# A change to a kernel

A Trainium2 kernel in raw Bass. Each change is traced through the code before it is run; then its result is given, and at the end why.

## The inputs

From the reference program:

~~~python
D_MODEL = 2048
BATCH = 1
SEQ = 256
DEPTH = 1
D_MIX = D_MODEL
HG_DK = 128
HG_DV = 128
HG_WIDTH = D_MIX // 2
HG_HEADS = HG_WIDTH // HG_DV
HG_QK = HG_HEADS * HG_DK
GDN_DK = 128
GDN_DV = 128
GDN_WIDTH = D_MIX - HG_WIDTH
GDN_HEADS = GDN_WIDTH // GDN_DV
GDN_QK = GDN_HEADS * GDN_DK
CONV_K = 4
CHUNK = 64
D_FF = 4 * D_MODEL
N_MOD = 6
EPS = 1e-6
HG_COLS = 2 * HG_QK + 2 * HG_WIDTH
GDN_CONV_CH = 2 * GDN_QK + GDN_WIDTH
GDN_COLS = GDN_CONV_CH + GDN_WIDTH + 2 * GDN_HEADS
IN_COLS = HG_COLS + GDN_COLS
HEAD_DIM = 64
Q_BLOCK = 128
RMS_EPS = 1e-6
MASK_VALUE = -1e30
ALIBI_MAX_EXP = 8.0
FOX_HEADS = 7
NSA_HEADS = 8
NSA_KV_GROUPS = 2
NSA_CMP_LEN = 32
NSA_CMP_STRIDE = 16
NSA_SEL_BLOCK = 64
NSA_TOP_N = 16
NSA_WINDOW = 512
NSA_FORCE_SCORE = 1e4
DIL_CONFIGS = ((128, 1), (512, 4), (2048, 16))
DIL_HEADS_PER_GROUP = 3
DIL_HEADS = DIL_HEADS_PER_GROUP * len(DIL_CONFIGS)
DIFF_HEADS = 4
DIFF_QK_DIM = 64
DIFF_V_DIM = 2 * DIFF_QK_DIM
NSA_KV = NSA_KV_GROUPS * HEAD_DIM
def setup_inputs(seed=0):
    out = dict(first_inputs(seed))
    for name, value in second_inputs(seed + 1).items():
        if name != "x":
            out[name + "_2"] = value
    return out
def setup_inputs(seed=0):
    import zlib
    import numpy as np
    out = dict(_drawn_inputs(seed))
    spreads = {}
    factors = {'post_mix_norm': 3.46,
     'pre_ffn_norm': 3.545,
     'post_ffn_norm': 3.823,
     'hg_norm': 4.441,
     'gdn_norm': 5.573,
     'ada_b_2': 2.953,
     'norm_mix_g_2': 8.0,
     'norm_ffn_g_2': 8.0,
     'fox_f_bias_2': 40.287,
     'nsa_cmp_pos_2': 7.829,
     'diff_lambda_2': 6.421,
     'diff_subln_g_2': 49.244,
     'final_norm_g_2': 21.22}
    for name, (base, spread) in spreads.items():
        noise = np.random.default_rng([zlib.crc32(name.encode()), seed]).standard_normal(out[name].shape)
        drawn = base * np.exp(spread * noise) if base else spread * noise
        out[name] = __import__('jax').numpy.asarray(drawn.astype(out[name].dtype))
    for name, factor in factors.items():
        out[name] = (out[name] * factor).astype(out[name].dtype)
    return out
~~~

## The kernel

This version passes the check below. Parts that the changes do not touch are left out, as marked.

~~~python
from contextlib import ExitStack
import numpy as np
import concourse.bass as bass
from concourse import mybir
ALU = mybir.AluOpType
ACT = mybir.ActivationFunctionType
AX = mybir.AxisListType
F32 = mybir.dt.float32
F32R = mybir.dt.float32r
I32 = mybir.dt.int32
P = 128
SEQ = 256
TT = SEQ // P
D = 2048
KT = D // P
NMOD = 6 * KT
# ... lines 17 to 20 left out
KG = 4
CW = 512
NT = CW // P
HH = 8
HP = P // 2
LEVELS = [64, 32, 16, 8, 4, 2, 1]
HQ, HF, HI, HG, GQ, GK, GV, GG = range(0, 64, 8)
# ... lines 28 to 55 left out
        self.source, self.unit, self.turns, self.first = source, unit, turns, first
# ... lines 57 to 65 left out
def refill(sp, core, stream, i, q):
    src = stream.source(i, q)
    ring = core.rows_ring if stream.by_rows else core.ring
    slot, rows = q % RING, src.shape[1] // HALVES
    if isinstance(i, int):
        slot = (stream.first + stream.unit * i + q) % RING
    for half in range(HALVES):
        if not isinstance(i, int):
            sp.wait_ge(core.used, i * (HALVES * stream.unit) + (HALVES * (stream.first + q - RING) + half + 1))
        elif stream.first + stream.unit * i + q >= RING:
            sp.wait_ge(core.used, HALVES * (stream.first + stream.unit * i + q - RING) + half + 1)
        at = slice(half * rows, (half + 1) * rows)
        sp.dma_start(ring[:, slot, at, 0:src.shape[2]], src[:, at, :]).then_inc(core.landed[slot][half], 16)
# ... lines 79 to 81 left out
def load_rest(sp, core, stream):
    if stream.unit % RING == 0:
        with sp.Fori(0, stream.turns - 1) as i:
            for q in range(RING, stream.unit):
                refill(sp, core, stream, i, q)
            for q in range(RING):
                refill(sp, core, stream, i + 1, q)
        for q in range(RING, stream.unit):
            refill(sp, core, stream, stream.turns - 1, q)
    else:
        for g in range(RING, stream.groups):
            refill(sp, core, stream, g // stream.unit, g % stream.unit)
def level_mask(nc, core, pool, mask, low, n):
    L = LEVELS[n]
# ... lines 96 to 106 left out
AK = 2
ASLOTS = 4
FIRST_ASLOTS = 10
IN_1_ASLOTS = 2
AGROUPS = KT // AK
ADA_BANK = 7
def ada_column(which, chunk):
    return NMOD * which + NT * chunk
def add_bias(nc, core, which, chunk, chunks, bank=ADA_BANK):
# ... lines 116 to 118 left out
    return nc.vector.tensor_tensor(core.mod[:, which, at:at + n], core.ps[:, bank, sums:sums + n],
                                   core.cols[:, bias:bias + n], ALU.add)
FOLD = 32
def fold_rows(nc, core, bank, column, rows):
    chunks = rows.shape[1]
    parts = rows.rearrange("p c (t g) -> p (c t) g", g=P // FOLD)
    for g in range(P // FOLD):
        ins = nc.tensor.matmul(core.ps[FOLD * g:FOLD * (g + 1), bank, column:column + NT * chunks], core.fold[:],
                               parts[:, :, g], start=True, stop=True, skip_group_check=True)
    return ins
class Ada:
    def __init__(self, ctx, nc, core, parts, turns, slots=ASLOTS, ring=None, acc=None, folded=True, rows=None):
        self.slots, self.landed, self.folded = slots, core.ada_landed[slots], folded
        self.nc, self.core, self.turns = nc, core, turns
        self.parts = [(w.rearrange("(g k p) n -> p g k n", p=P, k=AK), which, chunk0, stride)
                      for w, which, chunk0, stride in parts]
        self.per_turn = len(parts)
        self.per_slot = self.per_turn * AGROUPS // slots
        self.landed0, self.chunks0 = core.ada_landed_n[slots], core.ada_chunks
        core.ada_landed_n[slots] += turns * self.per_slot
        core.ada_chunks += turns * self.per_turn
# ... lines 140 to 145 stand in the diff
            self.rows = (rows if rows is not None else
                         sb(f"ada_rows_{self.chunks0}", [P, turns * self.per_turn, NT * P // FOLD]))
            self.groups, at = [], 0
            for which in sorted({which for _, which, _, _ in self.parts}):
                firsts = [chunk0 for _, of, chunk0, _ in self.parts if of == which]
                self.groups.append((which, min(firsts), len(firsts) * turns, at))
                at += len(firsts) * turns
    def row(self, i, c):
# ... lines 154 to 156 left out
    def load(self, queue, i, q):
        w, _, chunk0, stride = self.parts[q // AGROUPS]
        queue.dma_start(self.ring[:, q % self.slots], w[:, q % AGROUPS, :, bass.ds((i * stride + chunk0) * CW, CW)]
                       ).then_inc(self.landed[q % self.slots], 16)
    def load_when_free(self, queue, i, q):
        steps = KT * self.per_turn
        queue.wait_ge(self.core.ada_steps, i * steps + (KT * self.chunks0 + AK * (q - self.slots + 1)))
        self.load(queue, i, q)
    def first_loads(self, queue):
        for q in range(self.slots):
            self.load(queue, 0, q)
    def other_loads(self, queue):
        n = self.per_turn * AGROUPS
        for load in range(self.slots, self.turns * n):
            self.load_when_free(queue, load // n, load % n)
    def multiply(self, dve, i):
        for s in range(self.per_turn * KT):
            self.step(dve, i, s)
    def step(self, dve, i, s):
        nc, core, n = self.nc, self.core, self.per_turn
        c, k = s // KT, s % KT
        which = self.parts[c][1]
        if s == 0:
            if self.folded:
# ... lines 181 to 192 stand in the diff
        else:
            dve.wait_ge(core.ada_steps, i * (KT * n) + (KT * (self.chunks0 + c) + k - 1))
            ins = nc.vector.scalar_tensor_tensor(out=acc, in0=w, scalar=number, in1=acc, op0=ALU.mult,
                                                 op1=ALU.add)
# ... lines 197 to 212 stand in the diff
        _, which, chunk0, stride = self.parts[c]
# ... lines 214 to 220 stand in the diff
        for c in range(self.per_turn):
            self.sum_part(pe, i, c)
    def sum_rows(self, pe):
        nc, core, chunks = self.nc, self.core, self.turns * self.per_turn
        pe.wait_ge(core.ada_sums_ready, self.chunks0 + chunks)
        for which, first, n, at in self.groups:
            ins = fold_rows(nc, core, ADA_BANK, ada_column(which, first), self.rows[:, at:at + n, :])
        ins.then_inc(core.ada_sums_taken, chunks)
    def add_biases(self, dve):
        dve.wait_ge(self.core.ada_sums_taken, self.chunks0 + self.turns * self.per_turn + 1)
        if self.folded:
            for which, first, n, _ in self.groups:
                add_bias(self.nc, self.core, which, first, n)
            return
        for _, which, chunk0, stride in self.parts:
            for i in range(self.turns):
                add_bias(self.nc, self.core, which, chunk0 + i * stride, 1)
PE_CHUNKS, PE_BANK, TURN_CHUNK = (6, 7), 6, 3
DVE_CHUNKS = (0, 4, 1, 5, 2)
def ada_group(nc, core, pe, n):
    stream = core.streams["ada_first"]
    g = stream.first + n
    kg, column = n % KG, NT * (n // KG)
    for k in range(KG):
# ... lines 245 to 247 left out
        for j in range(NT):
            ins = nc.tensor.matmul(core.ps[:, PE_BANK, column + j:column + j + 1],
                                   core.ring[:, g % RING, k, j * P:(j + 1) * P], core.c_act[:, kt:kt + 1],
# ... lines 251 to 254 left out
def add_group_bias(nc, core, chunk):
    at, sums = NT * chunk, NT * PE_CHUNKS.index(chunk)
    return nc.vector.tensor_tensor(core.mod[:, 0, at:at + NT], core.ps[:, PE_BANK, sums:sums + NT],
                                   core.cols[:, C_BADA + at:C_BADA + at + NT], ALU.add)
def input_factors(nc, core, first, end):
    return nc.vector.scalar_tensor_tensor(
        out=core.aff[:, 0, first:end], in0=core.mod[:, 0, KT + first:KT + end], scalar=1.0,
        in1=core.cols[:, C_PREMIX + first:C_PREMIX + end], op0=ALU.add, op1=ALU.mult)
# ... lines 263 to 266 left out
def shift_input(nc, core, act, n):
    for k in range(4 * n, 4 * n + 4):
        act.wait_ge(core.scaled, k + 1)
        ins = nc.scalar.activation(core.hT[:, k, :], core.hT[:, k, :], ACT.Identity, bias=core.mod[:, 0, k:k + 1])
    return ins
SUMS_SETUP = 0
def phase_setup(nc, core, t, ada):
# ... lines 274 to 278 left out
    with ExitStack() as ctx:
        x_in, vec_in, c_in, small_in, ones_done, ident_done, vec_t, c_t, x_t, x_free, made = (
            ctx.enter_context(nc.semaphore(n)) for n in
# ... lines 282 to 286 left out
        def _(sp):
            rows = lambda a, r: a.rearrange("l n -> (l n)").rearrange("(r p) -> r p", p=P)
            sp.dma_start(c_rows[0:KT], rows(t["c"], KT)).then_inc(c_in, 16)
            sp.dma_start(c_rows[KT:2 * KT], rows(t["c_2"], KT)).then_inc(c_in, 16)
            sp.dma_start(x_rows, t["x"][0].rearrange("(t p) f -> p t f", p=P)).then_inc(x_in, 16)
# ... lines 292 to 331 left out
        def _(act):
            def load(part, at, src):
                act.dma_start(vec_rows[at:at + src.shape[0], part, 0:src.shape[1]], src).then_inc(vec_in, 16)
# ... lines 335 to 408 left out
        def _(dve):
# ... lines 410 to 413 left out
            def summed(chunks):
                dve.wait_ge(core.ada_sums_taken, ada.chunks0 + chunks + 1)
# ... lines 416 to 465 left out
        ins = nc.tensor.matmul(core.ps[:, bank, 0:SEQ], core.ones[:], squares(k), start=(k == 0), stop=(k == KT - 1),
                               skip_group_check=True)
# ... lines 468 to 470 left out
        self.nc, self.core, self.link, self.squares, self.ready = nc, core, link, squares, ready
# ... lines 472 to 487 left out
class YSquares:
    y_stays = True
    def __init__(self, nc, core, link, squares, points, sum_point):
        self.nc, self.core, self.link = nc, core, link
        self.squares = lambda k: squares(k, 1)[:, 0, :]
        self.added = Additions(nc, core, link, squares, lambda tiles: (link.y_squared, link.ys + tiles), points,
                               sum_point)
        self.summed = self.added.tiles
    def square(self, k, acc):
        self.nc.scalar.activation(self.squares(k), acc, ACT.Square).then_inc(self.link.y_squared, 1)
# ... lines 498 to 503 left out
    def on_pe(self, pe, i, q):
        if (i, q) == self.added.sum_point:
            self.added.wait(pe)
# ... lines 507 to 521 left out
class XSquares:
    y_stays = False
    def __init__(self, nc, core, link, at, square_points, sum_points, gained=None, points=None, sum_point=None):
        self.nc, self.core, self.link, self.at, self.gained = nc, core, link, at, gained
        self.square_points, self.sum_points = square_points, sum_points
        self.summed = sum(len(tiles) for tiles in sum_points.values())
        self.added = None
# ... lines 529 to 550 left out
    def on_pe(self, pe, i, q):
        if self.added and (i, q) == self.added.sum_point:
            self.added.wait(pe)
# ... lines 554 to 568 left out
class Entry:
    def __init__(self, nc, core, link, gain, which, shift, scale, x_squares, y_squares=None, y=None, y_gain=None,
                 y_gate=None, last_y=None):
        self.nc, self.core, self.link, self.last_y = nc, core, link, last_y
# ... lines 573 to 575 left out
        self.x, self.x0 = x, x0
# ... lines 577 to 599 left out
    def high(self, act, n):
        for k in range(4 * n, 4 * n + 4):
            act.wait_ge(self.link.x_scaled, self.link.tiles + k + 1)
            self.nc.scalar.activation(self.x[:, k, 0, :], self.core.hT[:, k, :], ACT.Identity, bias=self.shift_of(k)
                                      ).then_inc(self.core.x_high, 1)
    def factors(self, dve):
        nc, core, v = self.nc, self.core, self.core.dve
# ... lines 607 to 618 left out
        nc, core, link, hT = self.nc, self.core, self.link, self.core.hT
# ... lines 620 to 648 left out
    def low(self, dve, k):
        dve.wait_ge(self.core.x_high, KT * self.x0 + k + 1)
        self.nc.vector.scalar_tensor_tensor(out=self.x[:, k, 1, :], in0=self.core.hT[:, k, :],
                                            scalar=self.shift_of(k), in1=self.x[:, k, 0, :].bitcast(F32),
                                            op0=ALU.add, op1=ALU.subtract).then_inc(self.core.x_low, 1)
class Eviction:
    takes_rests = True
    def __init__(self, nc, core, c):
        self.nc, self.core, self.c = nc, core, c
# ... lines 658 to 663 left out
    def add_main(self, dve, i, nt, to):
        dve.wait_ge(self.core.rests_out, i * (self.chunks * NT) + (self.rests0 + NT * self.c + nt + 1))
        self.nc.vector.tensor_tensor(to, self.main(self.c, nt), to, ALU.add).then_inc(self.core.free[self.c], 1)
# ... lines 667 to 687 left out
        nc, core = self.nc, self.core
# ... lines 689 to 752 left out
def phase_split_product(nc, core, name, following, last_step, evictions=None, ada=None, ada_turns=None, entry=None,
                        leaving=None, late=None):
    st = core.streams[name]
    tr0, f0 = core.tiles_ready_n, list(core.claimed)
    g0, x0 = core.split_groups, core.split_phases
# ... lines 758 to 769 left out
    with ExitStack() as ctx:
        with_ada = (ada_turns or st.turns) if ada else 0
        ring = None if wide else core.hT[:].rearrange("p a b -> p (a b)").rearrange(
            "p (s k n) -> p s k n", s=ASLOTS, k=AK)
        ada = Ada(ctx, nc, core, ada, with_ada, ring=ring) if ada else None
# ... lines 775 to 789 left out
        def acc(c, nt):
# ... lines 791 to 804 left out
        def empty(eng, which, i, c):
# ... lines 806 to 811 left out
            on, step = last_step
            if on == which:
                for nt in range(NT):
                    tile_done(eng, i, c, nt)
                    step(eng, i, NT * c + nt, acc(c, nt)).then_inc(core.free[c], 1)
# ... lines 817 to 824 left out
        def _(act):
            def high_x(n):
                if not wide:
                    tiles = slice(4 * n, 4 * n + 4)
                    nc.scalar.activation(x[:, tiles, 0, :], core.hT[:, tiles, :], ACT.Copy).then_inc(core.x_high, 4)
# ... lines 830 to 898 left out
        def _(dve):
            def low_x(n):
                if not wide:
                    tiles = slice(4 * n, 4 * n + 4)
                    dve.wait_ge(core.x_high, KT * x0 + 4 * (n + 1))
# ... lines 904 to 978 left out
        def _(pe):
            def parts_ready(i, q, k):
                c, kt = place(q, k)
                if entry:
                    if c == 0 and isinstance(i, int) and i == 0:
                        pe.wait_ge(core.x_low, KT * x0 + kt + 1)
                elif c == 0 and k == 0:
                    pe.wait_ge(core.x_low, KT * x0 + 4 * (kt // 4 + 1))
                pe.wait_ge(core.high_ready, row_tile(i, q, k) + 1)
            def group(i, q):
# ... lines 989 to 993 left out
                for n, (ks, nts) in enumerate(batches):
# ... lines 995 to 1011 left out
                    for k in ks:
                        kt, held = place(q, k)[1], (KG * q + k) % depth
                        if n == 0 or not by_tiles:
                            pe.wait_ge(core.used, i * (HALVES * st.unit) + (HALVES * (st.first + q) + k // take + 1))
# ... lines 1016 to 1023 left out
            def turn(i):
                for q in range(st.unit):
# ... lines 1026 to 1032 left out
                    for k in range(KG):
                        c, kt = place(q, k)
                        accs = [acc(c, nt) for nt in range(NT)]
# ... lines 1036 to 1048 left out
                        pe.wait_ge(core.used, i * (HALVES * st.unit) + (HALVES * (st.first + q) + k // take + 1))
# ... lines 1050 to 1070 left out
        if ada:
            @block.gpsimd
            def _(pool):
                if ring is not None:
                    pool.wait_ge(core.x_low, KT * (x0 + 1))
# ... lines 1076 to 1098 left out
        before = self.at[name] - self.COUNT
# ... lines 1100 to 1111 left out
        before = len(self.order) - len(self.banks)
# ... lines 1113 to 1130 left out
class Pace:
    def __init__(self, programs):
        self.slot, self.programs = -1, programs
    def until(self, slot):
        while self.slot < slot:
            yield
    def at(self, slot):
# ... lines 1138 to 1145 stand in the diff
X_LOW_SLOTS = {0: (0,), 3: (1,), 8: (2,), 23: (3,)}
LEVEL_SLOT, LEVEL_SLOTS, TURN_STEP_SLOT, TAP_SLOTS = 78, 15, 4, 3
ADA_SUM_SLOT, TURN_SUM_SLOT, GATE_SLOT = 28, 18, 28
def phase_in_1(nc, core, w_ada, w_in):
    st = core.streams["in_1"]
    big, ps, hT = core.big, core.ps, core.hT
    TILES = KG * st.unit
    SLOTS = TILES * st.turns
    LAST = st.turns - 1
    turn_of = {group * HH: turn for turn, group in enumerate(COLUMN_ORDER)}
    flat = lambda a, n: big[:, a:a + n, :].rearrange("p a b -> p (a b)")
    q_all, k_all = flat(HQ, HH), flat(HF, HH)
    NL = len(LEVELS) + 1
    f0, x0 = list(core.claimed), core.split_phases
# ... lines 1160 to 1164 left out
    steps = ("sig_ready", "f_ready", "lf_ready", "k_ready", "scanned", "diff_ready", "exp_ready", "prod_ready",
             "sq_ready", "rs_ready", "silu_ready", "convolved", "conv_act", "qk_squared", "qk_rooted", "z_ready", "softplus", "gates_in",
             "last_shift", "tapped", "added")
    qk_fill_slots = [head_slot + n for n in (-3, -2, -1, 1, 3, 5, 7, 9)]
    rooted = lambda part: flat((HQ, HF)[part], HH)
    def place(k):
        return k // 2, k % 2, 2 * (k % 2) + k // 2
    with ExitStack() as ctx:
        s = {n: ctx.enter_context(nc.semaphore(n)) for n in steps}
        for_heads = Ring(ctx, nc, "hgrn_bank", (4, 5, 6))
        ring = flat(GG, HH).rearrange("p (s k n) -> p s k n", s=IN_1_ASLOTS, k=AK)
        x = ctx.enter_context(nc.sbuf_tensor("in_1_h_parts", [P, KT, 2, SEQ], F32R))
        w = ctx.enter_context(nc.sbuf_tensor("in_1_weight_parts", [P, KG, 2, CW], F32R))
        X = ctx.enter_context(nc.sbuf_tensor("scaled", [P, 2, HH * SEQ], F32))
        A = ctx.enter_context(nc.sbuf_tensor("attn_t", [P, 3 * HH, P], F32))
        same, cross_of = A[:, 0:2 * HH, :], A[:, 2 * HH:3 * HH, :]
        EDGES = (slice(0, HP), slice(HP, P))
        TOP, LOW = EDGES
        turn_ada = Ada(ctx, nc, core, [(w_ada, 0, TURN_CHUNK, 1)], 1, ASLOTS,
# ... lines 1184 to 1192 stand in the diff
        b = hT[:, HH:2 * HH, :].rearrange("p a b -> p (a b)")
        block = ctx.enter_context(nc.Block())
        def evicted(eng, columns):
            for c in range(2):
                eng.wait_ge(core.free[c], f0[c] + NT * (turn_of[columns] + 2))
        def acc(c, nt):
            return ps[:, 2 * c + nt // 2, (nt % 2) * SEQ:(nt % 2 + 1) * SEQ]
        @block.sync
        def _(sp):
            for g in range(RING, st.groups):
# ... lines 1203 to 1210 stand in the diff
            def gates():
                yield from pace.until(GATE_SLOT)
                pe.wait_ge(s["gates_in"], 16)
                bank = for_heads.claim(pe, "gates", "act")
                for n in range(KT):
                    yield from pace.until(GATE_SLOT + n)
# ... lines 1217 to 1236 left out
            def level(l):
                for n in range(2):
# ... lines 1239 to 1242 left out
                    of = X[:, l % 2, n * 1024:(n + 1) * 1024]
# ... lines 1244 to 1283 left out
            def mean_squares():
                for n in range(4):
# ... lines 1286 to 1288 left out
                    nc.tensor.matmul(ps[:, bank, :], core.ones[:], X[:, 0, 512 * n:512 * n + 512], start=True,
# ... lines 1290 to 1299 left out
            for slot in range(SLOTS):
                i, q, k = slot // TILES, slot % TILES // KG, slot % KG
                c, row, part = place(k)
                kt = 2 * q + row
                if i == 0 and c == 0 and kt % 4 == 0:
                    pe.wait_ge(core.x_low, KT * x0 + kt + 4)
                pe.wait_ge(core.high_ready, slot + 1)
                for nt in range(NT):
                    if kt == 0 and nt % 2 == 0:
                        pe.wait_ge(core.free[c], i * NT + (f0[c] + nt + 2))
                    nc.tensor.matmul(acc(c, nt), w[:, k, 0, nt * P:(nt + 1) * P], x[:, kt, 0, :],
# ... lines 1311 to 1315 left out
                for nt in range(NT):
                    nc.tensor.matmul(acc(c, nt), w[:, k, 0, nt * P:(nt + 1) * P], x[:, kt, 1, :], start=False,
                                     stop=False, skip_group_check=True)
                    ins = nc.tensor.matmul(acc(c, nt), w[:, k, 1, nt * P:(nt + 1) * P], x[:, kt, 0, :], start=False,
                                           stop=(kt == KT - 1 and nt % 2 == 1), skip_group_check=True)
                    if kt == KT - 1 and nt == 1:
                        ins.then_inc(core.tile_ready, 1)
                ins.then_inc(core.parts_used, 1)
                pace.at(slot)
# ... lines 1325 to 1335 stand in the diff
                    pool.wait_ge(s["tapped"], n + 1)
                    to = hT[:, first + j, :]
                    for tap in (2, 1, 0):
                        back = 3 - tap
                        core.pool.link(pool, nc.gpsimd.tensor_tensor(to[:, back:SEQ], to[:, back:SEQ],
                                                                     taps[:, n % 2, tap, 0:SEQ - back], ALU.add))
                    pool.sem_inc(s["added"], 1)
                pool.sem_inc(s["convolved"], 1)
        @block.scalar
        def _(act):
            def high_x(n):
# ... lines 1347 to 1351 left out
                nc.scalar.activation(x[:, tiles, 0, :], hT[:, tiles, :], ACT.Copy).then_inc(core.x_high, 4)
            def empty(i, c):
                if i == turn_of[HG]:
                    act.wait_ge(s["added"], 3 * HH)
                for nt in range(NT):
                    if nt < 2:
                        act.wait_ge(core.tile_ready, 2 * i + c + 1)
                    else:
                        act.wait_ge(core.parts_used, TILES * (i + 1) - 2 * (1 - c))
                    nc.scalar.activation(big[:, HH * COLUMN_ORDER[i] + NT * c + nt, :], acc(c, nt), ACT.Copy
# ... lines 1362 to 1372 left out
            def forget():
                yield from pace.until(38)
                evicted(act, HF)
                nc.scalar.activation(flat(HF, HH), flat(HF, HH), ACT.Sigmoid).then_inc(s["sig_ready"], 1)
                yield from pace.until(48)
                act.wait_ge(s["f_ready"], 1)
                nc.scalar.activation(X[:, 1, :], X[:, 0, :], ACT.Ln).then_inc(s["lf_ready"], 1)
# ... lines 1380 to 1397 left out
            def level(l):
                yield from pace.until(level_slot(l) + 3)
                act.wait_ge(s["diff_ready"], l + 1)
                nc.scalar.activation(X[:, l % 2, :], X[:, l % 2, :], ACT.Exp).then_inc(s["exp_ready"], 1)
# ... lines 1402 to 1407 left out
            def taps_of(part, first, slot):
                for j in range(HH):
# ... lines 1410 to 1413 left out
                    if n == 0:
                        act.wait_ge(core.x_low, KT * (x0 + 1))
# ... lines 1416 to 1420 left out
                    if n >= 2:
                        act.wait_ge(s["added"], n - 1)
# ... lines 1423 to 1429 left out
            def silu(part, first, slot):
                yield from pace.until(slot)
                act.wait_ge(s["convolved"], part + 1)
                nc.scalar.activation(flat(GQ + part * HH, HH), hT[:, first:first + HH, :].rearrange("p a b -> p (a b)"),
# ... lines 1434 to 1440 left out
            def outputs():
                for n in range(4):
                    yield from pace.until(head_slot + 2 * n + 5)
                    bank = for_heads.wait_filled(act, ("o", n))
                    nc.scalar.activation(X[:, 0, 512 * n:512 * n + 512], ps[:, bank, :], ACT.Square
# ... lines 1446 to 1448 left out
            def roots():
                for n in range(4):
                    yield from pace.until(mean_slot + 2 * n + 5)
                    bank = for_heads.wait_filled(act, ("ss", n))
                    nc.scalar.activation(X[:, 1, 512 * n:512 * n + 512], ps[:, bank, :], ACT.Ln, bias=core.eps[:],
# ... lines 1454 to 1456 left out
                nc.scalar.activation(X[:, 1, :], X[:, 1, :], ACT.Exp, scale=-0.5).then_inc(s["rs_ready"], 1)
# ... lines 1458 to 1463 left out
                nc.scalar.activation(flat(HG, HH), flat(HG, HH), ACT.Silu).then_inc(s["silu_ready"], 1)
# ... lines 1465 to 1470 left out
            for slot in range(SLOTS):
                i, q, k = slot // TILES, slot % TILES // KG, slot % KG
                g, part = slot // KG, place(k)[2]
                if k < HALVES:
                    act.wait_ge(core.landed[g % RING][k], 16 * ((st.first + g) // RING + 1))
                if slot >= KG:
                    act.wait_ge(core.parts_used, slot - KG + 1)
                nc.scalar.activation(w[:, k, 0, :], core.ring[:, g % RING, part, :], ACT.Copy
                                     ).then_inc(core.high_ready, 1)
                for n in X_HIGH_SLOTS.get(slot, ()):
                    high_x(n)
# ... lines 1482 to 1488 stand in the diff
        def _(dve):
            v = core.dve
            def last_factors():
                dve.wait_ge(core.ada_sums_taken, len(DVE_CHUNKS) + 1)
                dve.wait_ge(core.used, HALVES * st.first)
                v.mark(add_bias(nc, core, 0, 2, 1, SUM_BANKS[4]))
# ... lines 1495 to 1498 left out
            def last_shift():
                dve.wait_ge(core.ada_sums_taken, turn_ada.chunks0 + 2)
                add_bias(nc, core, 0, TURN_CHUNK, 1).then_inc(s["last_shift"], 1)
            def low_x(n):
                tiles = slice(4 * n, 4 * n + 4)
                dve.wait_ge(core.x_high, KT * x0 + 4 * (n + 1))
# ... lines 1505 to 1509 left out
            def forget():
                for m in range(2):
# ... lines 1512 to 1514 left out
                    for h in range(4 * m, 4 * m + 4):
                        ins = nc.vector.tensor_scalar(X[:, 0, h * SEQ:(h + 1) * SEQ], big[:, HF + h, :],
                                                      core.lb[:, 1, h:h + 1], core.lb[:, 0, h:h + 1], ALU.mult,
                                                      ALU.add)
# ... lines 1519 to 1521 left out
                nc.vector.tensor_scalar(k_all, X[:, 0, :], -1.0, 1.0, ALU.mult, ALU.add).then_inc(s["k_ready"], 1)
                for m in range(4):
# ... lines 1524 to 1527 left out
                    for z in range(4 * m, 4 * m + 4):
                        ins = nc.vector.tensor_tensor_scan(b[:, z * P:(z + 1) * P], core.ones[:],
                                                           X[:, 1, z * P:(z + 1) * P], 0.0, ALU.mult, ALU.add)
# ... lines 1531 to 1541 left out
            def level(l):
                L = P if l == 0 else LEVELS[l - 1]
                b0, b1 = halves(b, L)
                x0, x1 = halves(X[:, l % 2, :], L)
# ... lines 1546 to 1582 left out
            def gated():
# ... lines 1584 to 1593 left out
                for part in range(2):
                    keys = flat(GQ + part * HH, HH)
# ... lines 1596 to 1613 left out
            def forget_gates():
# ... lines 1615 to 1617 left out
                v.link(dve, nc.vector.tensor_scalar(r5, a, core.gdn_cols[:, 1:2], None, ALU.add))
# ... lines 1619 to 1622 left out
                v.link(dve, nc.vector.scalar_tensor_tensor(out=r4, in0=r5, scalar=0.0, in1=r4, op0=ALU.max,
                                                           op1=ALU.add))
                v.link(dve, nc.vector.tensor_scalar(r4, r4, core.gdn_cols[:, 3:4], None, ALU.mult))
                for c in range(TT):
                    ins = nc.vector.tensor_tensor_scan(a[:, c * P:(c + 1) * P], core.ones[0:HH, :],
                                                       r4[:, c * P:(c + 1) * P], 0.0, ALU.mult, ALU.add)
                v.link(dve, ins)
            pace = Pace([forget(), forget_gates(), diagonal()] + [level(l) for l in range(NL)] + [gated()])
            step_slot = lambda n: 2 + 3 * n // 2
            for slot in range(SLOTS):
                i, k = slot // TILES, slot % KG
                g, part = slot // KG, place(k)[2]
                dve.wait_ge(core.high_ready, slot + 1)
                ins = nc.vector.tensor_tensor(w[:, k, 1, :], core.ring[:, g % RING, part, :],
                                              w[:, k, 0, :].bitcast(F32), ALU.subtract)
                ins.then_inc(core.used if k >= 2 else core.low_ready, 1)
                for n in X_LOW_SLOTS.get(slot, ()):
                    low_x(n)
                if slot == 3:
                    last_factors()
                    scale_input(nc, core, 2)
                if slot == 5:
                    scale_input(nc, core, 3)
                if TURN_STEP_SLOT <= slot < TURN_STEP_SLOT + KT:
# ... lines 1647 to 1656 stand in the diff
    core.tiles_ready_n += 2 * st.turns
    for c in range(2):
        core.claimed[c] += NT * st.turns
def phase_gdn(nc, core, w_ada):
    big, ps = core.big, core.ps
    flat = lambda a, n: big[:, a:a + n, :].rearrange("p a b -> p (a b)")
    blocks = lambda a: flat(a, HH).rearrange("p (n t) -> p n t", t=P)
    q_all, k_all = flat(GQ, HH), flat(GK, HH)
# ... lines 1665 to 1680 left out
    with ExitStack() as ctx:
# ... lines 1682 to 1690 left out
        W = ctx.enter_context(nc.sbuf_tensor("gdn_work", [P, 5, HH * SEQ], F32))
        G1, QK, NT_, GB, BB = (W[:, n, :] for n in range(5))
        rows = ctx.enter_context(nc.sbuf_tensor("gdn_rows", [HH, 2, SEQ], F32))
        gates = core.gates[0:HH].rearrange("p (a t) -> p a t", a=2)
        pc = ctx.enter_context(nc.sbuf_tensor("gdn_token_cols", [P, 8, HH], F32))
        C0, C1, C2, C3 = 0, 8, 16, 24
        squares = lambda a: flat(a, HH // 2).rearrange("p (n t) -> p n t", t=HP)
# ... lines 1698 to 1700 left out
        value = lambda c, h: big[:, GV + h, c * P:(c + 1) * P]
        S = G1.rearrange("p (n t) -> p n t", t=P)[:, 0:HH, :]
        incl = ctx.enter_context(nc.sbuf_tensor("incl", [P, P], F32))
        low_mask = ctx.enter_context(nc.sbuf_tensor("low_mask", [P, len(LEVELS), P], F32))
        low_square, up_square = (ctx.enter_context(nc.sbuf_tensor(n, [P, len(LEVELS), HP], F32)) for n in (
            "low_square", "up_square"))
        ident_square = ctx.enter_context(nc.sbuf_tensor("ident_square", [P, HP], F32))
        ada = Ada(ctx, nc, core, [(w_ada, 0, chunk, 1) for chunk in GDN_CHUNKS], 1)
# ... lines 1709 to 1737 left out
        def _(act):
# ... lines 1739 to 1767 left out
            for l in range(NI):
# ... lines 1769 to 1781 left out
                if l == 1:
                    nc.scalar.activation(flat(GG, HH), flat(GG, HH), ACT.Silu).then_inc(silu_ready, 1)
# ... lines 1784 to 1908 left out
        def _(dve):
# ... lines 1910 to 2018 left out
            for n, at in enumerate(quarters):
                dve.wait_ge(sq_ready, n + 1)
                nc.vector.scalar_tensor_tensor(
                    out=o[:, at], in0=ps[:, banks.bank(("o", n)), :], scalar=core.cols[:, C_GDNNORM:C_GDNNORM + 1],
                    in1=flat(GG, HH)[:, at], op0=ALU.mult, op1=ALU.mult).then_inc(banks.emptied["dve"], 1)
# ... lines 2024 to 2030 left out
def phase_swiglu(nc, core, entry, w_ada_2):
    with ExitStack() as ctx:
# ... lines 2033 to 2035 left out
        phase_split_product(nc, core, "gate_up", "down", None,
                            [GateEviction(nc, core, gate, gate_ready, gate_used),
                             UpEviction(nc, core, sums, gate, gate_ready, gate_used)],
                            ada=[(w_ada_2, 1, 20, 1)], ada_turns=4, entry=entry)
# ... lines 2040 to 2054 left out
def phase_write_out(nc, core, link, x_squares, out):
# ... lines 2056 to 2059 left out
    with ExitStack() as ctx:
# ... lines 2061 to 2109 left out
        def _(sp):
            rows = out[0].rearrange("(t p) f -> p t f", p=P)
            for n in range(4):
                t, f = n % 2, 1024 * (n // 2)
                if t == 0:
                    sp.wait_ge(copied_act, 2 * (n // 2) + 2)
                else:
                    sp.wait_ge(copied_dve, 2 * (n // 2) + 2)
                sp.dma_start(rows[:, t, f:f + 1024], y[:, t, f:f + 1024]).then_inc(stored, 16)
            sp.wait_ge(stored, 64)
HD = 64
FOX, NSA, DIL, DIFF, GROUPS = 7, 8, 9, 4, 2
# ... lines 2122 to 2209 left out
def phase_mixer(nc, core, entry, mix, t, w_ada_2):
    st = core.streams["in_2"]
    g0, x0 = core.split_groups, core.split_phases
    big, ps, tok = core.big, core.ps, tokens(core)
# ... lines 2214 to 2226 left out
    with ExitStack() as ctx:
# ... lines 2228 to 2262 left out
        def _(pe):
# ... lines 2264 to 2396 left out
            for c, banks in enumerate(chunks):
                chunk_width = IN_2[c][1]
                for kt in range(KT):
                    kg, k = kt // KG, kt % KG
                    if c == 0:
                        pe.wait_ge(core.x_low, KT * x0 + kt + 1)
# ... lines 2403 to 2427 left out
        def _(act):
# ... lines 2429 to 2436 left out
            def load_compress_weights():
                yield from pace.until(18)
                act.wait_ge(core.x_low, KT * (x0 + 1))
# ... lines 2440 to 2445 left out
            def empty(c):
                chunk_width = IN_2[c][1]
                act.wait_ge(core.parts_used, row_tile(c + 1, 0))
                for u, units in enumerate(chunks[c]):
                    bank = (uses_before[c] + u) % DENSE
                    for (kind, at, width, *rest), part, col, n in units:
# ... lines 2452 to 2460 left out
                        else:
                            tile, scale = rest
                            _, row = _stationary(chunk_width, at, width)
# ... lines 2464 to 2563 left out
        def _(pool):
# ... lines 2565 to 2584 left out
            for step in range(KT * MOD_CHUNKS):
                n, k = step // KT, step % KT
                if step >= MOD_RING:
                    pool.wait_ge(s["mod_steps"], step - MOD_RING + 1)
                pool.dma_start(mod_ring[:, step % MOD_RING, :], v[:, k, (MOD_CHUNK + n) * CW:(MOD_CHUNK + n + 1) * CW]
                               ).then_inc(mod_landed[step % MOD_RING], 16)
        @block.vector
        def _(dve):
# ... lines 2593 to 2671 left out
            def modulation(n):
                for k in range(KT):
                    yield from pace.until(MOD_SLOT + MOD_SLOTS * n + MOD_STEPS * k // KT)
                    step = KT * n + k
# ... lines 2676 to 2678 left out
                    dve.wait_ge(mod_landed[step % MOD_RING], 16 * (step // MOD_RING + 1))
# ... lines 2680 to 2682 left out
                    else:
                        dve.wait_ge(s["mod_steps"], step - 1)
                        nc.vector.scalar_tensor_tensor(
                            out=mod_acc[:, k % 2, :], in0=mod_ring[:, step % MOD_RING, :], scalar=number,
                            in1=mod_acc[:, k % 2, :], op0=ALU.mult, op1=ALU.add).then_inc(s["mod_steps"], 1)
# ... lines 2688 to 2690 left out
                nc.vector.tensor_reduce(mod_rows[:, n, :], mod_acc[:, 1, :].rearrange("p (b j) -> p b j", j=FOLD), AX.X,
                                        ALU.add).then_inc(s["mod_summed"], 1)
# ... lines 2693 to 2801 left out
class LateHeads:
    BANK = 5
    def __init__(self, nc, core, squared, summed, root, scaled, squares_at, roots_at):
        self.nc, self.core = nc, core
        self.squared, self.summed, self.rooted, self.scaled = squared, summed, root, scaled
        flat = lambda at: core.big[:, at:at + DIFF, :].rearrange("p a b -> p (a b)")
# ... lines 2808 to 2842 left out
def build(nc, t, out):
    with ExitStack() as ctx:
        core = Core()
        sb = lambda name, shape, dt=F32: ctx.enter_context(nc.sbuf_tensor(name, shape, dt))
        sem = lambda name: ctx.enter_context(nc.semaphore(name))
        core.ps = ctx.enter_context(nc.psum_tensor("accumulators", [P, 8, 512], F32))
        core.xT = sb("x_t", [P, KT, SEQ])
        core.hT = sb("h_t", [P, KT, SEQ])
        core.big = sb("wide", [P, 64, SEQ])
        core.ring = sb("weights", [P, RING, KG, CW])
        core.rows_ring = core.ring[:].rearrange("p s k n -> p s (k n)").rearrange("p s (k n) -> p s k n", n=2 * CW)
        core.cols = sb("small_vectors", [P, N_VEC])
        core.mod = sb("modulation", [P, 2, NMOD])
        core.c_act = sb("c_act", [P, 2 * KT])
        core.aff = sb("affine", [P, 1, KT])
        core.rs = sb("inv_rms", [P, SEQ])
        core.ident, core.ones = (sb(n, [P, P]) for n in ("ident", "ones"))
        core.pick = sb("pick", [P, HH, P])
        core.eps, core.one = sb("eps", [P, 1]), sb("one", [P, 1])
        core.fold = sb("fold", [P, FOLD])
        core.used = sem("weights_used")
        core.landed = [[sem(f"weights_landed_{s}_half_{h}") for h in range(HALVES)] for s in range(RING)]
        core.free = [sem("low_accumulators_free"), sem("high_accumulators_free")]
        core.tile_ready, core.relu_steps = sem("tile_ready"), sem("relu_steps")
        core.act, core.dve, core.pool = (Chain(sem(f"{n}_steps")) for n in ("scalar", "vector", "pool"))
        core.x_high, core.x_low, core.high_ready, core.low_ready, core.parts_used = (
            sem(n) for n in ("x_high_ready", "x_low_ready", "high_ready", "low_ready", "parts_used"))
        core.split_groups, core.split_phases = 0, 0
        core.tiles_ready_n, core.claimed = 0, [0, 0]
        core.rests_out, core.rests_n = sem("rests_out"), 0
        core.ada_chunks, core.ada_folded = 0, 0
        core.ada_folds = sem("ada_folds")
        core.norm_sems = [sem(n) for n in ("squares_ready", "sums_ready", "root_ready")]
        core.scaled = sem("input_scaled")
        core.ada_landed = {n: [sem(f"ada_landed_{n}_{s}") for s in range(n)] for n in (IN_1_ASLOTS, ASLOTS, FIRST_ASLOTS)}
        core.ada_landed_n = {IN_1_ASLOTS: 0, ASLOTS: 0, FIRST_ASLOTS: 0}
        core.ada_steps, core.ada_sums_ready, core.ada_sums_taken = (
            sem(f"ada_{n}") for n in ("steps", "sums_ready", "sums_taken"))
        core.streams, at = {}, 0
# ... lines 2882 to 2884 left out
        w_ada, w_ada_2 = t["w_ada"][0], t["ada_w_2"][0]
        first = w_ada.rearrange("(g k p) n -> p g k n", p=P, k=KG)
        for name, source, unit, turns in (
                ("ada_first", lambda i, q: first[:, q, :, PE_CHUNKS[i] * CW:(PE_CHUNKS[i] + 1) * CW], KG,
                 len(PE_CHUNKS)),
                ("in_1", by_rows(t["w_in"][0]), TURN, 8),
                ("out_1", by_columns(t["w_out"][0]), TURN, 2),
                ("ff_1", by_columns(t["w_ff1"][0]), TURN, 8),
# ... lines 2893 to 2901 left out
        def into_squared(dst, squares):
            def step(eng, i, tile, acc):
                k = i * (2 * NT) + tile
                squares.square(k, acc)
                return nc.scalar.activation(dst[:, k, :], acc, ACT.Copy)
            return step
        def add_to_x(gate):
            def step(eng, i, tile, acc):
                k = i * (2 * NT) + tile
                x = core.xT[:, bass.ds(k, 1), :].rearrange("p a b -> p (a b)")
                return nc.vector.scalar_tensor_tensor(out=x, in0=acc, scalar=core.mod[:, 1, bass.ds(k + gate, 1)],
                                                      in1=x, op0=ALU.mult, op1=ALU.add)
# ... lines 2914 to 2916 left out
        core.lb = for_mixing("lower_bounds", [P, 2, HH])
        core.up_mask = for_mixing("up_mask", [P, len(LEVELS), P])
        core.gates = for_mixing("gates", [P, 2 * SEQ])
        core.gdn_cols = for_mixing("gdn_cols", [HH, 4])
        core.w_gates = for_mixing("w_gates", [P, KT, 2 * HH])
        with ExitStack() as setup:
            ada = Ada(setup, nc, core, [(w_ada, 0, chunk, 1) for chunk in DVE_CHUNKS], 1, FIRST_ASLOTS,
# ... lines 2924 to 2939 left out
        with ExitStack() as ff_ctx:
            sums = ff_ctx.enter_context(nc.sbuf_tensor("ff_sums", [P, NT, SEQ], F32))
            phase_split_product(nc, core, "ff_1", "ff_2", None, [ReluEviction(nc, core, c, sums) for c in range(2)],
                                ada=[(w_ada_2, 1, 0, 1)], entry=entry)
        y_squares = YSquares(nc, core, after_ff_2, lambda k, n: core.hT[:, 8 + k:8 + k + n, :] if k < 8 else
                             core.big[:, k - 8:k - 8 + n, :], {(1, 5): (8, [(0, 4, 4), (0, 2, 2), (0, 1, 1)])}, (1, 8))
        phase_split_product(nc, core, "ff_2", "in_2", ("act", into_squared(core.hT, y_squares)),
                            ada=[(w_ada, 0, 20, 2), (w_ada, 0, 21, 2), (w_ada_2, 1, 8, 2), (w_ada_2, 1, 9, 2)], leaving=y_squares)
# ... lines 2948 to 2987 left out
~~~

## The check

Each version is built for the chip and then run in the instruction-level simulator with its race detector on. The run must end, and the outputs must be finite and agree with the reference within bounds. A version can fail by a data race, a semaphore race, a deadlock, NaN or inf, wrong values, a read of memory that it has not written, or a refusal by the build. The simulator fills memory that was never written with NaN and refuses most reads of bytes that still belong to an earlier tile.

## Change 1, to the kernel above

~~~diff
--- before.py
+++ after.py
@@ -140,6 +140,7 @@
         sb = lambda name, shape: ctx.enter_context(nc.sbuf_tensor(name, shape, F32))
         self.ring = ring if ring is not None else sb(f"ada_weights_{self.chunks0}", [P, slots, AK, CW])
         self.acc = acc if acc is not None else sb(f"ada_sums_{self.chunks0}", [P, self.per_turn, 2, CW])
+        self.accs = self.acc.shape[1]
         if folded:
             self.folds0 = core.ada_folded
             core.ada_folded += turns * self.per_turn
@@ -181,12 +182,14 @@
                 dve.wait_ge(core.ada_sums_ready, i * n + self.chunks0)
             else:
                 dve.wait_ge(core.ada_sums_taken, i * n + (self.chunks0 + 1))
+        if k == 0 and c >= self.accs:
+            dve.wait_ge(core.ada_sums_ready, i * n + (self.chunks0 + c - self.accs + 1))
         q = c * AGROUPS + k // AK
         if k % AK == 0:
             dve.wait_ge(self.landed[q % self.slots],
                         i * (16 * self.per_slot) + 16 * (self.landed0 + q // self.slots + 1))
         w = self.ring[:, q % self.slots, k % AK, :]
-        acc = self.acc[:, c, k % 2, :]
+        acc = self.acc[:, c % self.accs, k % 2, :]
         number = core.c_act[:, KT * which + k:KT * which + k + 1]
         if k < 2:
             ins = nc.vector.tensor_scalar(acc, w, number, None, ALU.mult)
@@ -197,16 +200,16 @@
         ins.then_inc(core.ada_steps, 1)
         if k == KT - 1:
             dve.wait_ge(core.ada_steps, i * (KT * n) + KT * (self.chunks0 + c + 1))
-            added = nc.vector.tensor_tensor(self.acc[:, c, 0, :], self.acc[:, c, 0, :], self.acc[:, c, 1, :], ALU.add)
+            added = nc.vector.tensor_tensor(self.acc[:, c % self.accs, 0, :], self.acc[:, c % self.accs, 0, :], self.acc[:, c % self.accs, 1, :], ALU.add)
             if not self.folded:
                 added.then_inc(core.ada_sums_ready, 1)
                 return
             added.then_inc(core.ada_folds, 1)
             dve.wait_ge(core.ada_folds, i * (2 * n) + (2 * (self.folds0 + c) + 1))
-            nc.vector.transpose(self.acc[:, c, 1, :], self.acc[:, c, 0, :]).then_inc(core.ada_folds, 1)
+            nc.vector.transpose(self.acc[:, c % self.accs, 1, :], self.acc[:, c % self.accs, 0, :]).then_inc(core.ada_folds, 1)
             dve.wait_ge(core.ada_folds, i * (2 * n) + (2 * (self.folds0 + c) + 2))
             row = self.rows[:, bass.ds(self.row(i, c), 1), :].rearrange("p a b -> p (a b)")
-            nc.vector.tensor_reduce(row, self.acc[:, c, 1, :].rearrange("p (b j) -> p b j", j=FOLD), AX.X, ALU.add
+            nc.vector.tensor_reduce(row, self.acc[:, c % self.accs, 1, :].rearrange("p (b j) -> p b j", j=FOLD), AX.X, ALU.add
                                     ).then_inc(core.ada_sums_ready, 1)
     def sum_part(self, pe, i, c, bank=ADA_BANK):
         nc, core = self.nc, self.core
@@ -214,7 +217,7 @@
         pe.wait_ge(core.ada_sums_ready, i * self.per_turn + (self.chunks0 + c + 1))
         for j in range(NT):
             column = i * (NT * stride) + (ada_column(which, chunk0) + j)
-            ins = nc.tensor.matmul(core.ps[:, bank, bass.ds(column, 1)], self.acc[:, c, 0, j * P:(j + 1) * P],
+            ins = nc.tensor.matmul(core.ps[:, bank, bass.ds(column, 1)], self.acc[:, c % self.accs, 0, j * P:(j + 1) * P],
                                    core.ones[:, 0:1], start=True, stop=True, skip_group_check=True)
         ins.then_inc(core.ada_sums_taken, 1)
     def sum_partitions(self, pe, i):
@@ -1138,8 +1141,8 @@
         self.slot = slot
         for program in self.programs:
             next(program, None)
-GDN_CHUNKS = (15, 16, 17)
-LEVEL_STEPS = (2, 2, 2, 2, 2)
+GDN_CHUNKS = (16, 17)
+LEVEL_STEPS = (2, 1, 1, 1, 1)
 STEPS_BEFORE_KEYS, STEPS_BEFORE_OUTPUTS = 5, 2
 AFTER_REFILL = {2: (2, 3), 3: (4,), 4: (5,), 5: (6, 7), 6: (8,), 7: (9,)}
 X_HIGH_SLOTS = {0: (0,), 3: (1,), 6: (2,), 22: (3,)}
@@ -1184,9 +1187,13 @@
                        X[:].rearrange("p a b -> p (a b)").rearrange("p (s k n) -> p s k n", s=ASLOTS, k=AK),
                        A[:].rearrange("p b t -> p (b t)")[:, 0:2 * CW].rearrange(
                            "p (c z n) -> p c z n", c=1, z=2), folded=False)
-        ada = Ada(ctx, nc, core, [(w_ada, 0, 2 * NT, 1)], LAST, IN_1_ASLOTS, ring,
-                  rows=core.mod[:].rearrange("p w n -> p (w n)")[:, 2 * NMOD - LAST * NT * P // FOLD:2 * NMOD].rearrange(
-                      "p (c b) -> p c b", c=LAST))
+        ada_rows = core.mod[:].rearrange("p w n -> p (w n)")[:, 2 * NMOD - (LAST + 1) * NT * P // FOLD:2 * NMOD].rearrange(
+            "p (c b) -> p c b", c=LAST + 1)
+        pair_ada = Ada(ctx, nc, core, [(w_ada, 0, 2 * NT + c, 1) for c in range(2)], 1, ASLOTS,
+                       flat(GV, 2 * HH).rearrange("p (s k n) -> p s k n", s=ASLOTS, k=AK),
+                       ctx.enter_context(nc.sbuf_tensor("turn_sums", [P, 1, 2, CW], F32)), rows=ada_rows[:, 0:2])
+        ada = Ada(ctx, nc, core, [(w_ada, 0, 2 * NT + 2, 1)], LAST - 1, IN_1_ASLOTS, ring, pair_ada.acc,
+                  rows=ada_rows[:, 2:])
         taps = big[:, HG:HG + 6, :].rearrange("p (a b) t -> p a b t", a=2)
         gate_work = A[0:HH, 0:4, :].rearrange("p b t -> p (b t)")
         both_gates = A[0:2 * HH, 6:8, :].rearrange("p b t -> p (b t)")
@@ -1203,8 +1210,8 @@
                 i, q = g // st.unit, g % st.unit
                 refill(sp, core, st, i, q)
                 for n in AFTER_REFILL.get(q, ()):
-                    if 1 <= i + n // st.unit < st.turns:
-                        ada.load_when_free(sp, i - 1 + n // st.unit, n % st.unit)
+                    if 2 <= i + n // st.unit < st.turns:
+                        ada.load_when_free(sp, i - 2 + n // st.unit, n % st.unit)
             prefetch(sp, core, core.streams["out_1"])
         @block.tensor
         def _(pe):
@@ -1325,11 +1332,15 @@
                 if slot == TURN_SUM_SLOT:
                     turn_ada.sum_partitions(pe, 0)
                 if i == LAST and slot % TILES == ADA_SUM_SLOT:
+                    pair_ada.sum_rows(pe)
                     ada.sum_rows(pe)
         @block.gpsimd
         def _(pool):
             turn_ada.first_loads(pool)
             turn_ada.other_loads(pool)
+            pool.wait_ge(core.x_high, KT * (x0 + 1))
+            pair_ada.first_loads(pool)
+            pair_ada.other_loads(pool)
             for part, first in ((0, 0), (1, 0), (2, HH)):
                 for j in range(HH):
                     n = HH * part + j
@@ -1482,7 +1493,7 @@
                 if i and slot % TILES in (0, 2):
                     empty(i - 1, slot % TILES // 2)
                 pace.at(slot)
-            act.wait_ge(core.ada_steps, KT * (ada.chunks0 + LAST))
+            act.wait_ge(core.ada_steps, KT * (ada.chunks0 + LAST - 1))
             for c in range(2):
                 empty(LAST, c)
         @block.vector
@@ -1647,10 +1658,13 @@
                     turn_ada.step(dve, 0, slot - TURN_STEP_SLOT)
                 if slot == TURN_SUM_SLOT + 3:
                     last_shift()
+                if 0 <= slot - TILES < 2 * KT:
+                    pair_ada.step(dve, 0, slot - TILES)
                 for n in range(KT):
-                    if i and step_slot(n) == slot % TILES:
-                        ada.step(dve, i - 1, n)
+                    if i > 1 and step_slot(n) == slot % TILES:
+                        ada.step(dve, i - 2, n)
                 pace.at(slot)
+            pair_ada.add_biases(dve)
             ada.add_biases(dve)
     core.split_groups += st.groups
     core.split_phases += 1
~~~

### Trace

1. The hunks in order.
 - `Ada.__init__`: new `self.accs = self.acc.shape[1]`.
 - `step`, `sum_part`: accumulator index `c` becomes `c % self.accs`; a new DVE wait on `ada_sums_ready` when `k == 0 and c >= self.accs`.
 - Constants: `GDN_CHUNKS` drops 15, `LEVEL_STEPS` shrinks.
 - `phase_in_1` objects: `ada_rows` grows to LAST+1 chunks in `core.mod`; new `pair_ada` (chunks 8, 9; ring `flat(GV, 2 * HH)`; sums `turn_sums`); `ada` now takes chunks 10 on, LAST-1 turns, sharing `pair_ada.acc`.
 - SP: `ada.load_when_free` is shifted by one turn.
 - PE: `pair_ada.sum_rows`. Pool: a wait on `x_high`, then the pair loads.
 - ACT: final `ada_steps` wait uses LAST-1.
 - DVE: `pair_ada.step` at slots TILES to TILES+31; `ada.step` from turn 2; `pair_ada.add_biases`.

2. Constants. `place(k)` gives rows `k % 2`, and `kt = 2 * q + row` must cover KT = 16, so `st.unit` is 8 and TILES is 32. With 8 turns, SLOTS = 256 and LAST = 7. AGROUPS = 8. Chunk counts: setup 5, `turn_ada.chunks0` = 5, `pair_ada.chunks0` = 6, `ada.chunks0` = 8 with 6 turns, total 14. GDN adds 2, giving 16; the old sum was 6 + 7 + 3 = 16. The totals agree.

3. Does the rows view overlap live `mod` columns? NMOD = 96; `ada_rows` takes 8 * 16 = 128 columns, flat 64 to 191. Chunks 8 to 15 write columns 32 to 63. They only touch at 64, so `add_biases` does not overwrite rows. Chunks 16 and 17 (64 to 71) are written in the later phase. This closes.

4. Can one accumulator serve two chunks of the pair? At s = 16, c = 1, accs = 1, the wait is `ada_sums_ready` >= 6 + 1 - 1 + 1 = 7, which the reduce of chunk 0 raises. `ada` at its first step waits for 0 + 8, which the second reduce raises. The shared accumulator is ordered. Space: `turn_sums` is 4 KiB, equal to the default [P, 1, 2, CW] sums that `ada` previously allocated, so nothing grows here.

5. Landing counts. `turn_ada` leaves `ada_landed_n[4]` = 2; the pair has per_slot 16 // 4 = 4 and landed0 2, so its waits are 16 * 3 up to 16 * 6. The pool issues loads 0 to 3, then 4 to 15 with waits 98, 100, ... 120. Load 4 needs pair steps 0 and 1 (`ada_steps` 98), which is the release of slot 0. The last wait, 120, comes from pair step 23 at slot 55. The pool's `x_high` wait of 16 (x0 = 0) is met by the ACT copy at slot 22. No cycle among these.

6. Pair ring against `ada` ring. The pair ring covers tiles 48 to 63: slot 2 is 56 to 59 and slot 3 is 60 to 63. The `ada` ring is `flat(GG, HH)`: its slot 0 is 56 to 59 and slot 1 is 60 to 63. Does an early `ada` load overwrite pair data? `load_when_free` for (0, 0) waits for 16 * 8 + 2 * (0 - 2 + 1) = 126, that is 30 pair steps; pair group 14, in pair slot 2, is read by steps 28 and 29. For (0, 1) it waits 128, all pair steps. The memory is protected exactly. What that wait costs the SP queue remains to be tested.

7. Run the SP loop near the end of turn 1. For each g it does `refill(sp, core, st, i, q)`, then the loads in `AFTER_REFILL`.
 - g = 8 to 13 (i = 1, q = 0 to 5): the entries 2 to 7 give `1 + 0`, which fails `2 <=`; nothing is loaded.
 - g = 14 (q = 6): n = 8, `1 + 8 // 8` = 2 passes. The call is `ada.load_when_free(sp, 0, 0)`, so SP stops at `ada_steps` >= 126.
 - g = 15 (q = 7) is refilled only after that wait passes.

8. When does `ada_steps` reach 126? Before the pair it is 96 (six chunks of 16). DVE issues `pair_ada.step(dve, 0, slot - TILES)` once per slot, so the 30th step, s = 29, stands in the iteration of slot 61. No other step increments stand between: `ada.step` needs `i > 1`, and its own waits begin above these counts. At the end of slot 59 the pair has done s = 0 to 27 and the count is 124.

9. Can DVE reach slot 61 while SP waits? Each iteration starts with `dve.wait_ge(core.high_ready, slot + 1)`. Slot 60 needs ACT's weight copy of slot 60, with `g = slot // KG` = 15, k = 0. ACT first does `act.wait_ge(core.landed[g % RING][k], 16 * ((st.first + g) // RING + 1))`, the landing of group 15. That DMA is the refill of g = 15, behind SP's blocked wait. Could group 15 have been prefetched? The loop starts at RING, so only groups below RING precede it; a ring slot is 4 * 512 * 4 = 8 KiB per partition, and 16 of them would take 128 KiB. With `big` at 64 KiB, `xT` and `hT` at 16 KiB each, that is already 224 KiB, over the roughly 208 KiB usable that the Trainium skill's SBUF page gives. So group 15 comes from this loop.

10. The cycle: SP waits for DVE step 29 (slot 61); DVE waits for ACT's copy of slots 60 and 61; ACT waits for group 15; group 15 waits for SP. The queue order of each engine's program fixes every link, so timing cannot break it.

11. Does the earlier schedule explain why the same table was harmless? There, at g = 14, the load was (1, 0) with wait 16 + 96 - 2 = 110, the 14th step of the turn. `step_slot(13)` = 2 + 39 // 2 = 21, so slot 53, inside group 13, already refilled. The new pair ends at slot 63 instead of slot 56 or earlier, and that moves the needed step beyond the issued groups. The contrast confirms the arithmetic.

12. Remaining places. ACT's final wait is 16 * (8 + 6) = 224 = 14 * 16, attainable in itself. PE `sum_rows` for the pair waits `ada_sums_ready` 8, then 14 for `ada`; its increments of `ada_sums_taken` (2, then 6) match `add_biases`. The use of GV by an eviction depends on `COLUMN_ORDER`, whose definition is left out; `evicted(act, HF)` at slot 38 shows turn 0 is HF, and turn 1 is evicted only from slot 64. These are not reached before the stall.

13. Ranking: the cycle of step 10 is certain on every schedule and occurs in turn 1 of `phase_in_1`. The memory and counter checks found no earlier fault. The forecast is a deadlock among SP, ACT and DVE, at SP's wait for `ada_steps` 126 after refilling group 14.

Verdict before the run: it deadlocks (chance of passing: 3 in 100).

### Result

The version deadlocked.

~~~text
DeadlockException: Deadlock detected!
simulate(): machine quiescent with 44 timeline(s) still parked — deadlock:
  core 0 I-2049: parked on SemWait { wait: SyncWait { sync_type: semaphore, id: 114, ant_name: Some("high_ready"), wait_mode: sem_ge_imm, wait_value: Some(61), wait_reg: None }, receive_overhead_ns: 29 }
  core 0 I-2069: parked on Devi
~~~

## Why change 1 failed

Another version passed the same check. Against the failing version:

~~~diff
--- before.py
+++ after.py
@@ -1145,6 +1145,8 @@
 LEVEL_STEPS = (2, 1, 1, 1, 1)
 STEPS_BEFORE_KEYS, STEPS_BEFORE_OUTPUTS = 5, 2
 AFTER_REFILL = {2: (2, 3), 3: (4,), 4: (5,), 5: (6, 7), 6: (8,), 7: (9,)}
+BEHIND_PAIR = {7: (8, 9)}
+PAIR_SLOT = 28
 X_HIGH_SLOTS = {0: (0,), 3: (1,), 6: (2,), 22: (3,)}
 X_LOW_SLOTS = {0: (0,), 3: (1,), 8: (2,), 23: (3,)}
 LEVEL_SLOT, LEVEL_SLOTS, TURN_STEP_SLOT, TAP_SLOTS = 78, 15, 4, 3
@@ -1209,7 +1211,7 @@
             for g in range(RING, st.groups):
                 i, q = g // st.unit, g % st.unit
                 refill(sp, core, st, i, q)
-                for n in AFTER_REFILL.get(q, ()):
+                for n in (BEHIND_PAIR if i == 1 else AFTER_REFILL).get(q, ()):
                     if 2 <= i + n // st.unit < st.turns:
                         ada.load_when_free(sp, i - 2 + n // st.unit, n % st.unit)
             prefetch(sp, core, core.streams["out_1"])
@@ -1658,14 +1660,14 @@
                     turn_ada.step(dve, 0, slot - TURN_STEP_SLOT)
                 if slot == TURN_SUM_SLOT + 3:
                     last_shift()
-                if 0 <= slot - TILES < 2 * KT:
-                    pair_ada.step(dve, 0, slot - TILES)
+                if 0 <= slot - PAIR_SLOT < 2 * KT:
+                    pair_ada.step(dve, 0, slot - PAIR_SLOT)
                 for n in range(KT):
                     if i > 1 and step_slot(n) == slot % TILES:
                         ada.step(dve, i - 2, n)
                 pace.at(slot)
+            ada.add_biases(dve)
             pair_ada.add_biases(dve)
-            ada.add_biases(dve)
     core.split_groups += st.groups
     core.split_phases += 1
     core.tiles_ready_n += 2 * st.turns
~~~

In turn 1, SP refills group 14 (q = 6) and then takes n = 8 from `AFTER_REFILL`: `1 + 8 // 8` is 2, so it runs `ada.load_when_free(sp, 0, 0)`. That waits for `ada_steps` >= 16 * 8 + 2 * (0 - 2 + 1) = 126.

The count before the pair is 96, so 126 needs pair step 29. `pair_ada.step(dve, 0, slot - TILES)` places it at slot 61. DVE must first pass slot 60, `dve.wait_ge(core.high_ready, slot + 1)`, which is value 61. ACT raises that only after group 15 lands, and group 15 is SP's next refill, behind its blocked wait.

The message prints `high_ready` with `wait_value: Some(61)`. DVE or PE is likely the parked engine, since both use that wait; the closing SP link follows from the code.

`BEHIND_PAIR = {7: (8, 9)}` moves the wait for 126 behind the refill of group 15, where the wait for 128 already stood. `PAIR_SLOT = 28` puts step 29 at slot 57 and step 31 at slot 59, inside group 14. By this arithmetic either of these two edits alone opens the cycle (not run singly). The third edit swaps the two `add_biases` calls; they stand after the slot loop and take no part in the cycle. The deciding rule comes from the code: each queue issues its waits in order. A chip would hang too, since the semaphore cycle depends on no timing.

The trace in hindsight. The forecast was right. Steps 7 to 10 decided it: wait 126, step 29 at slot 61, group 15 behind SP's wait; the printed value 61 is the slot 60 wait they named. Steps 7 and 9 rest on `RING` and `TURN`, which are left out; step 9 excludes a ring of 16, while one of 15 would also skip group 14, and 15 * 8 + 64 + 16 + 16 = 216 KiB exceeds 208 as well. Step 12's eviction doubt rests on the left-out `COLUMN_ORDER`; the deadlock run does not settle it. No second fault was named; step 12 checks only the counts of `add_biases`, not that the pair's wait of 6 + 2 + 1 = 9 lets DVE read bank 7 while PE may still write it in `ada.sum_rows`, which the swapped order in the passing version excludes.

To carry over. When compute steps move to later slots, recompute each wait on their counter in the queue that also issues the weight refills: the awaited step must need only groups that queue has already issued before the wait.
